# A change to a kernel

A Trainium2 kernel in Tile. Each change is traced through the code before it is run; then its result is given, and at the end why.

## The inputs

From the reference program:

~~~python
D_MODEL = 1024
BATCH = 1
SEQ = 256
DEPTH = 2
D_MIX = D_MODEL
SSD_INNER = D_MODEL // 2
SSD_HEAD_DIM = 64
SSD_HEADS = SSD_INNER // SSD_HEAD_DIM
SSD_GROUPS = 2
SSD_HEADS_PER_GROUP = SSD_HEADS // SSD_GROUPS
SSD_STATE = 64
SSD_CONV = 4
SSD_CHUNK = 128
SSD_CONV_DIM = SSD_INNER + 2 * SSD_GROUPS * SSD_STATE
DT_MIN = 0.001
DT_MAX = 0.1
MLA_HEADS = 4
MLA_Q_RANK = D_MODEL // 4
MLA_KV_RANK = D_MODEL // 8
MLA_NOPE = 64
MLA_ROPE = 32
MLA_V = 64
MLA_OUT = MLA_HEADS * MLA_V
MLA_SCALE = (MLA_NOPE + MLA_ROPE) ** -0.5
MLA_Q_BLOCK = 128
ROPE_THETA = 10000.0
GM_GROUPS = 4
GM_GROUP_DIM = 64
GM_WIDTH = GM_GROUPS * GM_GROUP_DIM
GM_CHUNK = 128
IN_SIZES = (SSD_INNER, SSD_INNER, SSD_GROUPS * SSD_STATE, SSD_GROUPS * SSD_STATE, SSD_HEADS,
            MLA_Q_RANK, MLA_KV_RANK, MLA_ROPE, GM_WIDTH, GM_WIDTH)
D_IN = sum(IN_SIZES)
D_FF = 2816
N_EXPERTS = 8
TOP_K = 2
DN_ALPHA = (2 * DEPTH) ** 0.25
DN_BETA = (8 * DEPTH) ** -0.25
LN_EPS = 1e-5
RMS_EPS = 1e-6
def setup_inputs(seed=0):
    out = dict(first_inputs(seed))
    for name, value in second_inputs(seed + 1).items():
        if name != "x":
            out[name + "_2"] = value
    return out
def setup_inputs(seed=0):
    import zlib
    import numpy as np
    out = dict(_drawn_inputs(seed))
    spreads = {}
    factors = {'ssd_conv_b': 3.813,
     'ssd_d': 4.956,
     'ssd_norm_w': 4.964,
     'mla_q_norm': 8.0,
     'mla_kv_norm': 8.0,
     'gm_ln_g': 8.0,
     'gm_ln_b': 8.0,
     'b_mod_2': 3.017,
     'norm_mix_2': 8.0,
     'moba_q_norm_2': 8.0,
     'moba_k_norm_2': 8.0,
     'moba_out_norm_2': 8.0,
     'diff_q_norm_2': 8.0,
     'diff_k_norm_2': 8.0,
     'diff_lambda_2': 4.617,
     'diff_subln_2': 8.0,
     'norm_ffn_2': 7.094}
    for name, (base, spread) in spreads.items():
        noise = np.random.default_rng([zlib.crc32(name.encode()), seed]).standard_normal(out[name].shape)
        drawn = base * np.exp(spread * noise) if base else spread * noise
        out[name] = __import__('jax').numpy.asarray(drawn.astype(out[name].dtype))
    for name, factor in factors.items():
        out[name] = (out[name] * factor).astype(out[name].dtype)
    return out
~~~

## The kernel

This version passes the check below. Parts that the changes do not touch are left out, as marked.

~~~python
import math
from contextlib import ExitStack, contextmanager
import numpy as np
import concourse.bass as bass
import concourse.tile as tile
from concourse import mybir
from concourse._compat import with_exitstack
F32 = mybir.dt.float32
F32R = mybir.dt.float32r
BF16 = mybir.dt.bfloat16
I32 = mybir.dt.int32
ACT = mybir.ActivationFunctionType
ALU = mybir.AluOpType
AX = mybir.AxisListType
PSUM = bass.MemoryType.PSUM
D = 1024
KD = 8
T = 256
FF = 2816
NE = 8
EPS_LN = 1e-5
EPS = 1e-6
ALPHA = (2 * 2) ** 0.25
MLA_SCALE = 96 ** -0.5
NEG = -1.0e30
C_ID, C_LE, C_LT, C_NEG, C_RT, C_COS, C_SIN, C_INV, C_IOTA, C_TIE, C_END = np.cumsum(
# ... lines 27 to 37 left out
    cos, sin = np.cos(ang), np.sin(ang)
    rt = np.ones((128, T), np.float32)
    rt[64:80], rt[80:96] = cos.T, cos.T
    rt[96:112], rt[112:128] = -sin.T, sin.T
    out[:, C_RT:C_COS] = rt
    out[:, C_COS:C_SIN] = cos.reshape(2, 128, 16).transpose(1, 0, 2).reshape(128, 32)
    out[:, C_SIN:C_INV] = sin.reshape(2, 128, 16).transpose(1, 0, 2).reshape(128, 32)
    out[:, C_INV:C_IOTA] = np.float32(500000.0) ** (-np.arange(0, 16, 2, dtype=np.float32) / np.float32(16))
    out[:, C_IOTA:C_TIE] = i[None, :]
    e = np.arange(8)
    out[:, C_TIE:C_END] = (e[None, :] < e[:, None]).reshape(1, 64)
    return out
class _Net:
    def __init__(self, ctx, tc, a, out):
        self.tc, self.nc, self.a, self.out = tc, tc.nc, a, out
        self.pools = {}
        self.ctx = ctx
        for name, bufs in (("const", 1), ("raw", 5), ("hi", 5), ("lo", 5), ("x", 3), ("h", 1),
                           ("t", 32), ("macc", 1), ("gate", 2), ("col", 10)):
            self.pools[name] = ctx.enter_context(tc.tile_pool(name=name, bufs=bufs))
        self.n = 0
    def tl(self, pool, shape, dt=F32, tag=None, bufs=None):
        self.n += 1
        kw = {} if bufs is None else {"bufs": bufs}
        return self.pools[pool].tile(shape, dt, name=f"{pool}{self.n}", tag=tag or pool, **kw)
    def sc(self, shape, dt=F32):
        b = int(np.prod(shape[1:])) * (2 if dt == BF16 else 4)
        pool = "t" if b <= 128 else "sh" if b <= 512 else "s1" if b <= 1088 else "s2" if b <= 2048 else "s4" if b <= 4096 else "s8"
        return self.tl(pool, shape, dt)
    @contextmanager
    def phase(self, **sizes):
        saved = dict(self.pools)
        with ExitStack() as st:
            for name, bufs in sizes.items():
                kw = {"space": PSUM} if name in ("pp", "pa", "ya") else {}
                self.pools[name] = st.enter_context(self.tc.tile_pool(name=name, bufs=bufs, **kw))
            yield
        self.pools = saved
    def ps(self, shape=(128, 512), dt=F32):
        self.n += 1
        return self.pools["pp"].tile(list(shape), dt, name=f"ps{self.n}", tag="pp")
    def acc(self):
        self.n += 1
        return self.pools["pa"].tile([128, 512], F32, name=f"pa{self.n}", tag="pa")
    def ya(self):
        self.n += 1
        return self.pools["ya"].tile([128, 512], F32, name=f"ya{self.n}", tag="ya")
    def raw(self, src):
        k, n = src.shape[1], src.shape[2]
        t = self.tl("raw", [128, 2048])
        v = t[:, :k * n].rearrange("p (k n) -> p k n", k=k)
        self.nc.sync.dma_start(out=v, in_=src)
        return v
    def split(self, v):
        k, n = v.shape[1], v.shape[2]
        H, L = [], []
        for z in range(0, k, k // 2):
            m = k // 2
            h = self.tl("hi", [128, 1024], F32R)[:, :m * n].rearrange("p (k n) -> p k n", k=m)
            l = self.tl("lo", [128, 1024], F32R)[:, :m * n].rearrange("p (k n) -> p k n", k=m)
            self.nc.scalar.copy(h, v[:, z:z + m])
            self.nc.vector.tensor_tensor(l, v[:, z:z + m], h.bitcast(F32), ALU.subtract)
            H += [h[:, j] for j in range(m)]
            L += [l[:, j] for j in range(m)]
        return H, L
    def wcol(self, w, c0, n=256):
        return self.split(self.raw(w.rearrange("(k p) n -> p k n", p=128)[:, :, c0:c0 + n]))
    def wrow(self, w, r0):
        return self.split(self.raw(w.rearrange("(k p) n -> p k n", p=128)[:, r0:r0 + 2, :]))
    def mm3(self, out, a, b, start, stop):
        mm = self.nc.tensor.matmul
        mm(out, lhsT=a[0], rhs=b[0], start=start, stop=False)
        mm(out, lhsT=a[0], rhs=b[1], start=False, stop=False)
        mm(out, lhsT=a[1], rhs=b[0], start=False, stop=stop)
    def mm(self, out, lhsT, rhs, start=True, stop=True):
        self.nc.tensor.matmul(out, lhsT=lhsT, rhs=rhs, start=start, stop=stop)
    def tr(self, out, in_):
        p = in_.shape[0]
        self.nc.tensor.transpose(out, in_, self.ident[:p, :p])
    def rsqrt(self, v, n):
        V = self.nc.vector
        vh = self.sc([128, n])
        V.tensor_scalar(vh, v, 0.5, None, ALU.mult)
        y = self.sc([128, n])
        V.tensor_scalar(y.bitcast(I32), v.bitcast(I32), -0.5, float(0x5F3759DF - 2 ** 31), ALU.mult, ALU.add)
        for _ in range(3):
            u = self.sc([128, n])
            if n == 1:
                V.scalar_tensor_tensor(u, y, vh[:, 0:1], y, ALU.mult, ALU.mult)
            else:
                V.tensor_tensor(u, y, y, ALU.mult)
                V.tensor_tensor(u, u, vh, ALU.mult)
            y2 = self.sc([128, n])
            V.scalar_tensor_tensor(y2, u, 1.5, y, ALU.subtract, ALU.mult)
            y = y2
        return y
    def evac_split(self, ps, hi, lo, A=None, B=None):
        S, V = self.nc.scalar, self.nc.vector
        if A is None:
            S.copy(hi, ps)
            V.tensor_tensor(lo, ps, hi.bitcast(F32), ALU.subtract)
            return
        if B is None:
            for j in range(2):
                S.activation(hi[:, j], ps[:, j], ACT.Copy, scale=A[j])
                V.scalar_tensor_tensor(lo[:, j], ps[:, j], A[j], hi[:, j].bitcast(F32), ALU.mult, ALU.subtract)
            return
        f = self.sc([128, 2, ps.shape[2]])
        S.activation(f[:, 0], ps[:, 0], ACT.Identity, bias=B[0], scale=A[0])
        V.tensor_scalar(f[:, 1], ps[:, 1], A[1], B[1], ALU.mult, ALU.add)
        S.copy(hi, f)
        V.tensor_tensor(lo, f, hi.bitcast(F32), ALU.subtract)
    def mod_src(self, key):
        l, s, name = key
        a = self.a
        j = {"shift": 0, "scale": 1, "gate": 2}[name]
        if l < 2:
            return a["ada_w"][l, s], a["ada_b"][l, s], j, 0
        return a["w_mod_2"][l - 2], a["b_mod_2"][l - 2], 3 * s + j, KD
    def mod_start(self, keys):
        self.modq = [k for k in keys if self.wanted is None or k in self.wanted]
        self.modpos = 0
    def fill(self, n):
        nc = self.nc
        V = nc.vector
        for _ in range(n):
# ... lines 164 to 166 left out
            w, b, j, c0 = self.mod_src(key)
            row = key[2] == "gate"
            if self.modpos == 0:
                self.modacc = self.tl("macc", [128, D])
# ... lines 171 to 177 left out
            c = self.csil[:, c0 + k:c0 + k + 1]
            if k == 0 and not row:
                V.tensor_scalar(acc, v, c, None, ALU.mult)
            else:
                V.scalar_tensor_tensor(acc, v, c, acc, ALU.mult, ALU.add)
            self.modpos += 1
            if self.modpos == KD:
                self.modpos = 0
                self.modq.pop(0)
                l, s, name = key
                if row:
                    g = self.tl("gate", [128, D])
                    for h in range(2):
                        p = self.ps()
# ... lines 192 to 206 left out
    def mod(self, l, s, name):
        assert (l, s, name) in self.mods, (l, s, name)
        return self.mods[(l, s, name)]
    def setup(self):
        nc, a = self.nc, self.a
        S, V = nc.scalar, nc.vector
# ... lines 213 to 233 left out
        def stack(tag, names, eng):
            r = self.sc([128, 128])
            q = 0
            for name in names:
                ap = a[name]
                n = int(np.prod(ap.shape)) // 128
                lead = " ".join("abc"[:len(ap.shape) - 1])
                eng.dma_start(out=r[q:q + n], in_=ap.rearrange(f"{lead} (k p) -> ({lead} k) p", p=128))
                self.off[name] = q
                q += n
            return r, q
        def columns(tag, r, q):
            p = self.ps()
            self.tr(p[:, 0:q], r[:q])
            c = self.tl("const", [128, q], tag=tag)
            V.tensor_copy(c, p[:, 0:q])
            return c
# ... lines 251 to 282 left out
    def lam_init(l):
        return 0.8 - 0.6 * math.exp(-0.3 * l)
    def c1(self, name, row):
        q = self.off[name] + row * KD
        return self.col1[:, q:q + KD]
    def rows(self, ap, n):
        t = self.sc([128, n])
        self.nc.gpsimd.dma_start(out=t, in_=ap.partition_broadcast(128))
        return t
    def load_x(self, src):
        x = self.tl("x", [128, 2, D])
        v = src.rearrange("(t p) d -> t p d", p=128)
        for t in range(2):
            self.nc.sync.dma_start(out=x[:, t], in_=v[t])
        return x
    def layer_norm(self, xr):
        V = self.nc.vector
        xn = self.tl("x", [128, 2, D])
        for t in range(2):
            st = self.sc([128, 2, 6])
            for h in range(2):
                V.bn_stats(st[:, h], xr[:, t, h * 512:(h + 1) * 512])
            mv = self.sc([128, 2])
            V.bn_aggr(mv, st)
            v = self.sc([128, 1])
            V.tensor_scalar(v, mv[:, 1:2], EPS_LN, None, ALU.add)
# ... lines 309 to 311 left out
    def rms_rows(self, x):
        S, V = self.nc.scalar, self.nc.vector
        xn = self.tl("x", [128, 2, D])
        for t in range(2):
            ss = self.sc([128, 1])
            S.activation(xn[:, t], x[:, t], ACT.Square, accum_out=ss)
            v = self.sc([128, 1])
            V.tensor_scalar(v, ss, 1.0 / D, EPS, ALU.mult, ALU.add)
            r = self.rsqrt(v, 1)
            V.tensor_scalar(xn[:, t], x[:, t], r, None, ALU.mult)
        return xn
    def affine(self, xn, g, b):
        V = self.nc.vector
        x = self.tl("x", [128, 2, D])
        gb = self.tl("raw", [128, 2048])
        for r, row in enumerate((g, b)):
            self.nc.sync.dma_start(out=gb[:, r * D:(r + 1) * D], in_=row.partition_broadcast(128))
        for t in range(2):
            V.tensor_tensor(x[:, t], xn[:, t], gb[:, 0:D], ALU.mult)
            V.tensor_tensor(x[:, t], x[:, t], gb[:, D:], ALU.add)
        return x
    def make_hf(self, xn, A, B):
        S, V = self.nc.scalar, self.nc.vector
# ... lines 335 to 345 left out
    def make_h(self, xn, A, B):
        hi = self.tl("h", [128, KD, T], F32R, tag="hh")
        lo = self.tl("h", [128, KD, T], F32R, tag="hl")
        for q in range(4):
            p = self.ps((128, 2, T))
            for t in range(2):
                for j in range(2):
                    k = 2 * q + j
                    self.tr(p[:, j, t * 128:(t + 1) * 128], xn[:, t, k * 128:(k + 1) * 128])
            s = slice(2 * q, 2 * q + 2)
            self.evac_split(p, hi[:, s], lo[:, s], [A[:, 2 * q + j:2 * q + j + 1] for j in range(2)],
                            [B[:, 2 * q + j:2 * q + j + 1] for j in range(2)])
        return hi, lo
    def ab(self, l, s, g=None, b=None):
        V = self.nc.vector
        sc, sh = self.mod(l, s, "scale"), self.mod(l, s, "shift")
        if g is None:
            return sc, sh
        A = self.tl("col", [128, KD])
        V.tensor_tensor(A, sc, g, ALU.mult)
        if b is None:
            return A, sh
        B = self.tl("col", [128, KD])
# ... lines 369 to 371 left out
    def resid_ln(self, get, x, gate):
        V = self.nc.vector
        xr = self.tl("x", [128, 2, D])
        for t in range(2):
            for h in range(2):
                s = slice(h * 512, (h + 1) * 512)
                V.tensor_tensor(xr[:, t, s], get(t, h), gate[:, s], ALU.mult)
            V.scalar_tensor_tensor(xr[:, t], x[:, t], ALPHA, xr[:, t], ALU.mult, ALU.add)
        return self.layer_norm(xr)
    def resid(self, get, x, gate):
        V = self.nc.vector
        xr = self.tl("x", [128, 2, D])
        for t in range(2):
            for h in range(2):
                s = slice(h * 512, (h + 1) * 512)
                V.tensor_tensor(xr[:, t, s], get(t, h), gate[:, s], ALU.mult)
            V.tensor_tensor(xr[:, t], x[:, t], xr[:, t], ALU.add)
        return xr
    def proj_nat(self, h, w, c0):
        W = self.wcol(w, c0)
        p = self.ps((128, 2, 256))
        for t in range(2):
            for k in range(KD):
                s = slice(t * 128, (t + 1) * 128)
                self.mm3(p[:, t], (h[0][:, k, s], h[1][:, k, s]), (W[0][k], W[1][k]), k == 0, k == KD - 1)
        return p
    def proj_tr(self, h, W, j, out):
        for k in range(KD):
            s = slice(j * 128, (j + 1) * 128)
            self.mm3(out, (W[0][k][:, s], W[1][k][:, s]), (h[0][:, k], h[1][:, k]), k == 0, k == KD - 1)
    def down(self, accs, blocks):
        mm = self.nc.tensor.matmul
        for t in range(2):
            s = slice(t * 128, (t + 1) * 128)
            for y, W, start, stop in blocks:
                for ia, ib in ((0, 0), (0, 1), (1, 0)):
                    for h in range(2):
                        mm(accs[t][h], lhsT=y[ia][:, s], rhs=W[ib][:, h * 512:(h + 1) * 512],
                           start=start and ia == 0 and ib == 0, stop=stop and ia == 1)
    def ffn(self, h, w1, w3, w2, fill):
        nc = self.nc
        S, V = nc.scalar, nc.vector
        accs = [[self.acc() for _ in range(2)] for _ in range(2)]
        nstep = FF // 256
        pend = []
        def flush():
            g, W, i = pend.pop(0)
            self.down(accs, [((g[0][:, j], g[1][:, j]), (W[0][j], W[1][j]), i == 0 and j == 0, i == nstep - 1 and j == 1)
                             for j in range(2)])
        for i in range(nstep):
            pss = []
            for w in (w1, w3):
                W = self.wcol(w, i * 256)
# ... lines 425 to 442 left out
    def mixer(self, l, h, fill):
        nc, a = self.nc, self.a
        S, V, G = nc.scalar, nc.vector, nc.gpsimd
# ... lines 446 to 450 left out
        wq = [self.sc([128, 4, 128]) for _ in range(2)]
        src = a["mla_w_qb"][l].rearrange("(k p) (h e) -> p k h e", p=128, h=4)
        for k in range(2):
            for d0, s0, n in ((0, 0, 96), (96, 80, 16), (112, 64, 16)):
                G.dma_start(out=wq[k][:, :, d0:d0 + n], in_=src[:, k, :, s0:s0 + n])
        wkv = self.sc([128, 4, 128])
        G.dma_start(out=wkv, in_=a["mla_w_kvb"][l].rearrange("p (h e) -> p h e", h=4))
# ... lines 458 to 471 left out
        for gi in range(3):
            W = self.wcol(w, 512 + 256 * gi)
# ... lines 474 to 509 left out
        sm = lambda: self.sc([128, 2, 8])
        ax, e, d, s, s2, pl, mx, dt = (sm() for _ in range(8))
        V.scalar_tensor_tensor(ax, dtx, -1.0, dtx, ALU.mult, ALU.max)
        S.activation(e, ax, ACT.Exp, scale=-1.0)
        V.tensor_scalar(d, e, 2.0, None, ALU.add)
        V.reciprocal(d, d)
        V.tensor_tensor(s, e, d, ALU.mult)
        V.tensor_tensor(s2, s, s, ALU.mult)
        V.tensor_scalar(pl, s2, 1.0 / 15, None, ALU.mult)
        for q in (13, 11, 9, 7, 5, 3):
            V.scalar_tensor_tensor(pl, pl, 1.0 / q, s2, ALU.add, ALU.mult)
        V.scalar_tensor_tensor(pl, pl, 1.0, s, ALU.add, ALU.mult)
        V.tensor_scalar(mx, dtx, 0.0, None, ALU.max)
# ... lines 523 to 554 left out
        self.mm(p, bn, xdd)
        st = self.sc([128, 512])
        S.copy(st, p)
        self.fill(fill)
        cb = self.sc([128, 2, 2, 128])
# ... lines 560 to 566 left out
        for c in range(2):
# ... lines 568 to 581 left out
            if c == 1:
                yo = self.sc([128, 512])
                for g in range(2):
                    p = self.ps()
                    r, q = slice(g * 64, g * 64 + 64), slice(g * 256, (g + 1) * 256)
                    self.mm(p[:, 0:256], cT[r, 128:256], st[r, q])
                    V.tensor_tensor(h64(yo[:, q]), h64(p[:, 0:256]), ecs[:, 4 * g:4 * g + 4].unsqueeze(2).to_broadcast([128, 4, 64]), ALU.mult)
                V.tensor_tensor(ys[c], ys[c], yo, ALU.add)
# ... lines 590 to 648 left out
        of = self.sc([128, 2, T])
# ... lines 650 to 654 left out
        for hd in range(4):
# ... lines 656 to 658 left out
            PT = self.probs_T(P)
            p = self.ps()
            hp = hd // 2
            self.mm(p[:, 0:T], vn[:, 0, hp * 128:(hp + 1) * 128], PT[:, 0:256], True, False)
            self.mm(p[:, 128:T], vn[:, 1, hp * 128:(hp + 1) * 128], PT[:, 256:384], False, True)
            q = slice((hd % 2) * 64, (hd % 2) * 64 + 64)
            S.copy(of[q, hp], p[q, 0:T])
# ... lines 666 to 723 left out
        for i, (r0, y) in enumerate(parts):
            W = self.wrow(wo, r0)
            self.down(accs, [((y[0][:, j], y[1][:, j]), (W[0][j], W[1][j]), i == 0 and j == 0, i == 3 and j == 1)
                             for j in range(2)])
        return lambda t, hh: accs[t][hh]
    def scores(self, qT, kT):
        p = self.acc()
        self.mm(p[:, 0:384], self.identb, self.maskb, True, False)
        self.mm(p[:, 0:128], qT[:, 0:128], kT[:, 0:128], False, False)
        self.mm(p[:, 128:384], qT[:, 128:256], kT[:, 0:256], False, True)
        return p
    def softmax(self, p, scale, scol, sm):
        S, V = self.nc.scalar, self.nc.vector
# ... lines 737 to 739 left out
        nb = self.sc([128, 2])
        if scol is None:
            V.tensor_scalar(nb, m, -scale, None, ALU.mult)
        else:
            V.scalar_tensor_tensor(nb, m, -1.0, scol, ALU.mult, ALU.mult)
        P = self.tl("P", [128, 384])
        for t, s in ((0, slice(0, 128)), (1, slice(128, 384))):
            S.activation(P[:, s], p[:, s], ACT.Exp, bias=nb[:, t:t + 1],
                         scale=scale if scol is None else scol[:, t:t + 1], accum_out=sm[:, t:t + 1])
        return P
    def probs_T(self, P):
        p = self.ps()
        for b in range(3):
            self.tr(p[:, b * 128:(b + 1) * 128], P[:, b * 128:(b + 1) * 128])
        PT = self.tl("P", [128, 384])
        self.nc.scalar.copy(PT, p[:, 0:384])
        return PT
    def route(self, xn, hf):
        nc, a = self.nc, self.a
        S, V, G = nc.scalar, nc.vector, nc.gpsimd
        wr = self.sc([128, KD, NE])
        G.dma_start(out=wr, in_=a["moe_router"][0].rearrange("(k p) e -> p k e", p=128))
        p = self.ps()
        for t in range(2):
            for k in range(KD):
                self.mm(p[:, t * 8:t * 8 + 8], hf[:, k, t * 128:(t + 1) * 128], wr[:, k], k == 0, k == KD - 1)
        L = self.sc([128, 2, NE])
        V.tensor_copy(L, p[:, 0:16].rearrange("p (t e) -> p t e", t=2))
        La = L[:, :, :, None].to_broadcast([128, 2, NE, NE])
        Lb = L[:, :, None, :].to_broadcast([128, 2, NE, NE])
        gt, eq = self.sc([128, 2, NE, NE]), self.sc([128, 2, NE, NE])
        V.tensor_tensor(gt, Lb, La, ALU.is_gt)
        V.tensor_tensor(eq, Lb, La, ALU.is_equal)
        tie = self.tie.rearrange("p (e f) -> p e f", e=NE)[:, None].to_broadcast([128, 2, NE, NE])
        V.tensor_tensor(eq, eq, tie, ALU.mult)
        V.tensor_tensor(gt, gt, eq, ALU.add)
        sel = self.sc([128, 2, NE])
        V.reduce_sum(sel, gt, axis=AX.X)
        V.tensor_scalar(sel, sel, 1.5, None, ALU.is_lt)
        m = self.sc([128, 2])
        V.reduce_max(m, L, axis=AX.X)
        gate = self.sc([128, 2, NE])
        V.tensor_tensor(gate, L, m.unsqueeze(2).to_broadcast([128, 2, NE]), ALU.subtract)
        S.activation(gate, gate, ACT.Exp)
        V.tensor_tensor(gate, gate, sel, ALU.mult)
        V.reduce_sum(m, gate, axis=AX.X)
        V.reciprocal(m, m)
        V.tensor_tensor(gate, gate, m.unsqueeze(2).to_broadcast([128, 2, NE]), ALU.mult)
        p = self.ps()
        self.mm(p[:, 0:8], self.tri_lt, sel[:, 0])
        self.mm(p[:, 8:16], self.ones, sel[:, 0], True, False)
        self.mm(p[:, 8:16], self.tri_lt, sel[:, 1], False, True)
        pos = self.sc([128, 2, NE])
        V.scalar_tensor_tensor(pos, p[:, 0:16].rearrange("p (t e) -> p t e", t=2), 1.0, sel, ALU.add, ALU.mult)
        V.tensor_scalar(pos, pos, -1.0, None, ALU.add)
        xh = self.tl("x", [128, 2, D], F32R)
        xl = self.tl("h", [128, 2, D], F32R, tag="hl")
        S.copy(xh, xn)
        V.tensor_tensor(xl, xn, xh.bitcast(F32), ALU.subtract)
        ysum = [[self.acc() for _ in range(2)] for _ in range(2)]
        for t in range(2):
            for h in range(2):
                self.mm(ysum[t][h].rearrange("p (q n) -> p q n", n=128), self.maskb[:, 128:256],
                        self.maskb[:, None, 128:256].to_broadcast([128, 4, 128]), True, False)
        p = self.ps()
        for t in range(2):
            self.mm(p[:, 0:8], self.ones, sel[:, t], t == 0, t == 1)
        cnt = self.sc([128, 1])
        V.reduce_max(cnt, p[:, 0:8], axis=AX.X)
        ci = self.sc([128, 1], I32)
        V.tensor_copy(ci, cnt)
        return pos, gate, xh, xl, ysum, ci
    def moe_over(self, st, A, B, MOE):
        pos, gate, xh, xl, ysum, ci = st
        most = self.nc.values_load(ci[0:1, 0:1], min_val=0, max_val=T)
        with self.tc.If(most > 128):
            if True:
                self.experts(128, pos, gate, xh, xl, A, B, ysum, self.granules(), False)
    def granules(self):
        a = self.a
        w1, w3, w2 = (a[n][0] for n in ("moe_w1", "moe_w3", "moe_w2"))
        order = []
        for e in range(NE):
            prev = None
            for f0 in [*range(0, FF, 512), FF]:
                n = min(512, FF - f0)
                if n:
                    kk = 2048 // n
                    for w in (w1[e], w3[e]):
                        wv = w.rearrange("(k p) n -> p k n", p=128)
                        order += [wv[:, k0:k0 + kk, f0:f0 + n] for k0 in range(0, KD, kk)]
                if prev is not None:
                    wv = w2[e].rearrange("(k p) n -> p k n", p=128)
                    order += [wv[:, k:k + 2] for k in range(prev // 128, f0 // 128, 2)]
                prev = f0
        return order
    def expert_in(self, base, es, pos, gate, xh, xl, A, B):
        S, V = self.nc.scalar, self.nc.vector
        P = self.sc([128, 2, 2, 128], F32R)
        for i, e in enumerate(es):
            for t in range(2):
                V.tensor_scalar(P[:, t, i], self.iota, float(base), pos[:, t, e:e + 1], ALU.add, ALU.is_equal)
        if base or es[0] % 4 == 0:
            hi, lo = (self.tl("xe", [128, KD, 2, 128], F32R, tag=t) for t in ("xeh", "xel"))
        else:
            hi, lo = self.tl("h", [128, KD, 2, 128], F32R, tag="hh"), self.tl("x", [128, KD, 2, 128], F32R)
        PT, gs = [], []
        yield hi, lo, PT, gs
        f3 = lambda ap: ap.rearrange("p k i s -> p k (i s)")
        for q in range(4):
            p = self.ps((128, 2, 256))
            for j in range(2):
                k = 2 * q + j
                for t in range(2):
                    for i, x in enumerate((xh, xl)):
                        self.mm(p[:, j], x[:, t, k * 128:(k + 1) * 128], P[:, t].rearrange("p i s -> p (i s)"),
                                t == 0 and i == 0, t == 1 and i == 1)
            s = slice(2 * q, 2 * q + 2)
            f = self.sc([128, 2, 256])
            for j in range(2):
                c = slice(2 * q + j, 2 * q + j + 1)
                S.activation(f[:, j], p[:, j], ACT.Identity, bias=B[:, c], scale=A[:, c])
            S.copy(f3(hi[:, s]), f)
            V.tensor_tensor(f3(lo[:, s]), f, f3(hi[:, s]).bitcast(F32), ALU.subtract)
            yield
        for i, e in enumerate(es):
            p = self.ps()
            for t in range(2):
                self.mm(p[:, 256:257], P[:, t, i].bitcast(F32), gate[:, t, e:e + 1], t == 0, t == 1)
            for t in range(2):
                self.tr(p[:, t * 128:(t + 1) * 128], P[:, t, i].bitcast(F32))
            pt = self.sc([128, T], F32R)
            S.copy(pt, p[:, 0:T])
            PT.append(pt)
            g = self.sc([128, 1])
            V.tensor_copy(g, p[:, 256:257])
            gs.append(g)
            yield
    def experts(self, base, pos, gate, xh, xl, A, B, ysum, order, last, ready=()):
        nc = self.nc
        S, V = nc.scalar, nc.vector
        mm = nc.tensor.matmul
        order = list(order)
        ready = list(ready)
        def weights():
            src = order.pop(0)
            if ready:
                return ready.pop(0)()
            return self.split(self.raw(src))
        blocks = [(f, min(512, FF - f)) for f in range(0, FF, 512)]
        new = lambda e: self.expert_in(base, (e, e + 1), pos, gate, xh, xl, A, B)
        nxt, got = new(0), None
        for e in range(NE):
            i = e % 2
            if i == 0:
                got = got or next(nxt)
                for _ in nxt:
                    pass
                hi, lo, PT, gs = got
                nxt = new(e + 2) if e + 2 < NE else iter(())
                got = None
            ya = [self.ya() for _ in range(2)]
            def down(prev, b0):
                g, f0 = prev
                W = weights()
                for b in range(2):
                    k = f0 // 128 + b0 + b
                    for ia, ib in ((0, 0), (0, 1), (1, 0)):
                        for h in range(2):
                            mm(ya[h], lhsT=g[ia][:, b0 + b], rhs=W[ib][b][:, h * 512:(h + 1) * 512],
                               start=k == 0 and ia == 0 and ib == 0, stop=k == FF // 128 - 1 and ia == 1)
            prev = None
            for f0, n in blocks:
                pss = []
                for w in range(2):
                    p = self.ps()
                    kk = 2048 // n
                    for k0 in range(0, KD, kk):
                        W = weights()
                        for k in range(k0, k0 + kk):
                            self.mm3(p[:, 0:n], (hi[:, k, i], lo[:, k, i]), (W[0][k - k0], W[1][k - k0]), k == 0, k == KD - 1)
                    pss.append(p)
                sa = self.sc([128, 512])
                S.activation(sa[:, 0:n], pss[0][:, 0:n], ACT.Silu)
                g = self.sc([128, 512])
                V.tensor_tensor(g[:, 0:n], sa[:, 0:n], pss[1][:, 0:n], ALU.mult)
                if prev is not None:
                    down(prev, 0)
                p = self.ps((128, 4, 128))
                nb = n // 128
                for b in range(nb):
                    self.tr(p[:, b], g[:, b * 128:(b + 1) * 128])
                gh, gl = self.sc([128, 4, 128], F32R), self.sc([128, 4, 128], F32R)
                S.copy(gh[:, 0:nb], p[:, 0:nb])
                V.tensor_tensor(gl[:, 0:nb], p[:, 0:nb], gh[:, 0:nb].bitcast(F32), ALU.subtract)
                if prev is not None:
                    down(prev, 2)
                    if f0 != 512 and not base:
                        got = got or next(nxt, None)
                        next(nxt, None)
                prev = (gh, gl), f0
            down(prev, 0)
            yh, yl = self.sc([128, 2, 512], F32R), self.sc([128, 2, 512], F32R)
            for h in range(2):
                S.activation(yh[:, h], ya[h], ACT.Copy, scale=gs[i])
                V.scalar_tensor_tensor(yl[:, h], ya[h], gs[i], yh[:, h].bitcast(F32), ALU.mult, ALU.subtract)
            for t in range(2):
                for h in range(2):
                    s = slice(t * 128, (t + 1) * 128)
                    self.mm(ysum[t][h], PT[i][:, s], yh[:, h], False, False)
                    self.mm(ysum[t][h], PT[i][:, s], yl[:, h], False, last and e == NE - 1)
    def rope_setup(self):
        nc, a = self.nc, self.a
        S, V, G = nc.scalar, nc.vector, nc.gpsimd
        pi = self.sc([128, 2], I32)
        G.dma_start(out=pi, in_=a["positions_2"].rearrange("b (t p) -> p (b t)", p=128))
        pf = self.sc([128, 2])
        V.tensor_copy(pf, pi)
# ... lines 958 to 962 left out
        MAGIC = 1.5 * 2.0 ** 23
        two_pi = 2 * math.pi
        def rnd(dst, src, unit):
            V.tensor_scalar(dst, src, 1.0 / unit, MAGIC, ALU.mult, ALU.add)
            V.tensor_scalar(dst, dst, MAGIC, None, ALU.subtract)
        def sub_round(x):
            n = sm()
            V.tensor_scalar(n, x, MAGIC, MAGIC, ALU.add, ALU.subtract)
            V.tensor_tensor(x, x, n, ALU.subtract)
# ... lines 972 to 1012 left out
    def attn2(self, l, h, fill):
        nc, a = self.nc, self.a
        S, V, G = nc.scalar, nc.vector, nc.gpsimd
# ... lines 1016 to 1040 left out
        def project(u):
            moba = u < 2
            b0 = (0 if moba else 1536) + (u % 2) * 256
            qk = [self.sc([128, 2, 256]) for _ in range(2)]
            ssq = self.sc([128, 2, 2, 4])
            pq = self.proj_nat(h, w, b0)
            sq = self.sc([128, 2, 256])
            S.activation(sq, pq, ACT.Square)
            V.reduce_sum(ssq[:, 0], sq.rearrange("p t (h d) -> p t h d", d=64), axis=AX.X)
            S.copy(qk[0], pq)
            pk = self.proj_nat(h, w, b0 + 512)
            sq = self.sc([128, 2, 256])
            S.activation(sq, pk, ACT.Square)
# ... lines 1054 to 1063 left out
            for i in range(2):
# ... lines 1065 to 1070 left out
                V.tensor_tensor(x[:, :, :, 0:16], m1, m2, ALU.add)
            pv = self.proj_nat(h, w, b0 + 1024)
            v = self.sc([128, 2, 256])
            S.copy(v, pv)
# ... lines 1075 to 1088 left out
        def attend(u, qkT, v, scol):
# ... lines 1090 to 1097 left out
            for hd in range(4):
                if moba:
                    PT = self.probs_T(Ps[hd])
                    vs = slice(hd * 64, (hd + 1) * 64)
                else:
# ... lines 1103 to 1111 left out
                    PT = self.probs_T(P0)
                    vs = slice((hd // 2) * 128, (hd // 2 + 1) * 128)
                self.mm(po[:, 0, vs], PT[:, 0:128], v[:, 0, vs])
                self.mm(po[:, 1, vs], PT[:, 128:256], v[:, 0, vs], True, False)
                self.mm(po[:, 1, vs], PT[:, 256:384], v[:, 1, vs], False, True)
            nh, dh = (4, 64) if moba else (2, 128)
            sq = self.sc([128, 2, 256])
            S.activation(sq, po, ACT.Square)
            hv = lambda ap: ap.rearrange("p t (h d) -> p t h d", d=dh)
            ms = self.sc([128, 2, nh])
            V.reduce_sum(ms, hv(sq), axis=AX.X)
            if moba:
                s2 = self.sc([128, 2, 4])
                sv = sums.rearrange("p h t -> p t h")
                V.scalar_tensor_tensor(s2, sv, EPS, sv, ALU.mult, ALU.mult)
                V.scalar_tensor_tensor(ms, ms, 1.0 / dh, s2, ALU.mult, ALU.add)
            else:
                V.tensor_scalar(ms, ms, 1.0 / dh, EPS, ALU.mult, ALU.add)
            ro = self.rsqrt(ms.rearrange("p t h -> p (t h)"), 2 * nh).rearrange("p (t h) -> p t h", t=2)
            on = self.sc([128, 2, 256])
            V.tensor_tensor(hv(on), hv(po), ro.unsqueeze(3).to_broadcast([128, 2, nh, dh]), ALU.mult)
            p = self.ps((128, 2, T))
            for j in range(2):
                for t in range(2):
                    self.tr(p[:, j, t * 128:(t + 1) * 128], on[:, t, j * 128:(j + 1) * 128])
            yh, yl = (self.tl("y", [128, 2, T], F32R) for _ in range(2))
            gcol = cc("moba_out_norm_2" if moba else "diff_subln_2")
            self.evac_split(p, yh, yl, [gcol, gcol])
            return yh, yl
        us = [project(0)]
        ys = []
        for u in range(4):
            if u < 3:
                us.append(project(u + 1))
            ys.append(attend(u, *us[u]))
            self.fill(fill)
        accs = [[self.acc() for _ in range(2)] for _ in range(2)]
        for u, y in enumerate(ys):
            W = self.wrow(wo, 2 * u)
            self.down(accs, [((y[0][:, j], y[1][:, j]), (W[0][j], W[1][j]), u == 0 and j == 0, u == 3 and j == 1)
                             for j in range(2)])
        return lambda t, hh: accs[t][hh]
    def run(self, first=0, last=8, x_in=None):
        a, nc = self.a, self.nc
        FFN = dict(s2=12, mraw=4, pp=4, pa=4)
        MIX = dict(sh=5, s1=9, s2=18, P=4, mraw=2, pp=4, pa=4)
        ROUTE = dict(sh=4, s1=2, s2=4)
        MOE = dict(xe=1, s1=4, s2=10, s4=2)
        ATT = dict(sh=5, s1=3, s2=13, P=4, y=8, mraw=2, pp=4, pa=4)
        SC, SH, GA = "scale", "shift", "gate"
        plan = {
            0: [(0, 0, SC), (0, 0, SH)],
            1: [(0, 0, GA), (0, 1, SC), (0, 1, SH)],
            2: [(0, 1, GA), (1, 0, SC), (1, 0, SH), (1, 0, GA), (1, 1, SC), (1, 1, SH)],
            3: [(1, 1, GA), (2, 0, SC), (2, 0, SH)],
            5: [(2, 0, GA), (2, 1, SC), (2, 1, SH), (2, 1, GA)],
            6: [(3, 0, SC), (3, 0, SH), (3, 1, SC), (3, 1, SH)],
            7: [(3, 0, GA), (3, 1, GA)],
        }
        self.mods = {}
        self.wanted = None
        if (first, last) != (0, 8):
            self.wanted = {((s - 1) // 2, (s - 1) % 2, n) for s in range(max(first, 1), last + 1) for n in (SC, SH, GA)}
            pre = [k for s in range(max(first, 1)) for k in plan.get(s, [])]
            plan = dict(plan)
            plan[0] = pre
        self.modq = []
        with self.phase(sh=12, s1=1, s2=3, mraw=8, pp=4, pa=4):
            self.early = True
            setup = self.setup()
            next(setup)
            self.mod_start(plan[0])
            x = self.load_x(x_in if x_in is not None else a["x"])
            xn, g, b, x_rows = x, None, None, None
            if first == 0:
                xn = self.layer_norm(x)
            self.fill(1000)
            for _ in setup:
                pass
            if first == 0:
                g, b = self.c1("ln0_g", 0), self.c1("ln0_b", 0)
                x_rows = (a["ln0_g"], a["ln0_b"])
            self.rope_setup()
            self.early = False
        for s in range(max(first, 1), min(last, 4) + 1):
            l, i = (s - 1) // 2, (s - 1) % 2
            with self.phase(**(MIX if i == 0 else FFN if l == 0 else dict(pp=2, ya=2, pa=4))):
                A, B = self.ab(l, i, g, b)
                if s == 4:
                    with self.phase(**ROUTE):
                        hf = self.make_hf(xn, A, B)
                        x = self.affine(xn, *x_rows) if x_rows is not None else x
                        st = self.route(xn, hf)
                    with self.phase(**MOE):
                        self.moe_over(st, A, B, MOE)
                        ysum = st[4]
                        self.experts(0, *st[:4], A, B, ysum, self.granules(), True)
                    get = lambda t, hh: ysum[t][hh]
                else:
                    h = self.make_h(xn, A, B)
                    if x_rows is not None:
                        x = self.affine(xn, *x_rows)
                    self.mod_start(plan.get(s, []))
                    if i == 0:
                        get = self.mixer(l, h, 2)
                    else:
                        get = self.ffn(h, a["ffn_w1"][0], a["ffn_w3"][0], a["ffn_w2"][0], 5)
                xn = self.resid_ln(get, x, self.mod(l, i, "gate"))
                g, b = self.c1("post_ln_g", s - 1), self.c1("post_ln_b", s - 1)
                x_rows = (a["post_ln_g"][l, i], a["post_ln_b"][l, i])
        if first < 5:
            x = self.affine(xn, *x_rows)
        for s in range(max(first, 5), last + 1):
            l, i = (s - 5) // 2, (s - 5) % 2
            with self.phase(**(FFN if i else ATT)):
                A, B = self.ab(2 + l, i, self.c1("norm_ffn_2" if i else "norm_mix_2", l))
                xn = self.rms_rows(x)
                h = self.make_h(xn, A, B)
                self.mod_start(plan.get(s, []))
                if i == 0:
                    get = self.attn2(l, h, 8)
                else:
                    get = self.ffn(h, a["w_gate_2"][l], a["w_up_2"][l], a["w_down_2"][l], 3)
                x = self.resid(get, x, self.mod(2 + l, i, "gate"))
        v = self.out.rearrange("(t p) d -> t p d", p=128)
        for t in range(2):
            nc.sync.dma_start(out=v[t], in_=x[:, t])
@with_exitstack
def kernel_body(ctx: ExitStack, tc: tile.TileContext, a: dict, out: bass.AP):
    _Net(ctx, tc, a, out).run()
_INS = [
    "x", "c", "ln0_g", "ln0_b", "ada_w", "ada_b", "post_ln_g", "post_ln_b", "w_in", "ssd_conv_w", "ssd_conv_b",
    "ssd_dt_bias", "ssd_a_log", "ssd_d", "ssd_norm_w", "mla_q_norm", "mla_w_qb", "mla_kv_norm", "mla_w_kvb",
    "gm_ln_g", "gm_ln_b", "gm_w_s", "gm_b_s", "w_out", "ffn_w1", "ffn_w3", "ffn_w2", "moe_router", "moe_w1",
    "moe_w3", "moe_w2", "c_2", "positions_2", "w_mod_2", "b_mod_2", "norm_mix_2", "w_in_2", "moba_q_norm_2",
    "moba_k_norm_2", "moba_out_norm_2", "diff_q_norm_2", "diff_k_norm_2", "diff_lambda_2", "diff_subln_2",
    "w_out_2", "norm_ffn_2", "w_gate_2", "w_up_2", "w_down_2",
]
def kernel(**inputs):
    import concourse.bacc as _bacc
    from concourse.bass_utils import run_bass_kernel_spmd as _run
    nc = _bacc.Bacc("TRN2", target_bir_lowering=False, num_devices=1)
    arrays = {f"in_{name}_dram": np.ascontiguousarray(inputs[name]) for name in _INS}
    arrays["in_consts_dram"] = _consts()
    aps = {
        name[3:-5]: nc.dram_tensor(name, v.shape, mybir.dt.from_np(v.dtype), kind="ExternalInput").ap()
# ... lines 1258 to 1260 left out
    out = nc.dram_tensor("out_0_dram", (1, T, D), F32, kind="ExternalOutput").ap()
# ... lines 1262 to 1266 left out
~~~

## The check

Each version is built for the chip and then run in the instruction-level simulator with its race detector on. The run must end, and the outputs must be finite and agree with the reference within bounds. A version can fail by a data race, a semaphore race, a deadlock, NaN or inf, wrong values, a read of memory that it has not written, or a refusal by the build. The simulator fills memory that was never written with NaN and refuses most reads of bytes that still belong to an earlier tile. Tile gives a tile its slot at its first write; tiles of one tag take their slots in the order in which the code first writes them, while other ready work may be reordered; a deadlock over slots is found when the kernel is built.

## Change 1, to the kernel above

~~~diff
--- before.py
+++ after.py
@@ -809,12 +809,11 @@
         ci = self.sc([128, 1], I32)
         V.tensor_copy(ci, cnt)
         return pos, gate, xh, xl, ysum, ci
-    def moe_over(self, st, A, B, MOE):
+    def moe_over(self, st, A, B):
         pos, gate, xh, xl, ysum, ci = st
         most = self.nc.values_load(ci[0:1, 0:1], min_val=0, max_val=T)
         with self.tc.If(most > 128):
-            if True:
-                self.experts(128, pos, gate, xh, xl, A, B, ysum, self.granules(), False)
+            self.experts(128, pos, gate, xh, xl, A, B, ysum, self.granules(), False)
     def granules(self):
         a = self.a
         w1, w3, w2 = (a[n][0] for n in ("moe_w1", "moe_w3", "moe_w2"))
@@ -883,9 +882,8 @@
         ready = list(ready)
         def weights():
             src = order.pop(0)
-            if ready:
-                return ready.pop(0)()
-            return self.split(self.raw(src))
+            v = ready.pop(0) if ready else self.raw(src)
+            return v if isinstance(v, tuple) else self.split(v)
         blocks = [(f, min(512, FF - f)) for f in range(0, FF, 512)]
         new = lambda e: self.expert_in(base, (e, e + 1), pos, gate, xh, xl, A, B)
         nxt, got = new(0), None
@@ -1203,9 +1201,12 @@
                         x = self.affine(xn, *x_rows) if x_rows is not None else x
                         st = self.route(xn, hf)
                     with self.phase(**MOE):
-                        self.moe_over(st, A, B, MOE)
+                        order = self.granules()
+                        ready = [self.raw(src) for src in order[:5]]
+                        ready = [self.split(v) for v in ready[:2]] + ready[2:] + [self.raw(order[5])]
+                        self.moe_over(st, A, B)
                         ysum = st[4]
-                        self.experts(0, *st[:4], A, B, ysum, self.granules(), True)
+                        self.experts(0, *st[:4], A, B, ysum, order, True, ready)
                     get = lambda t, hh: ysum[t][hh]
                 else:
                     h = self.make_h(xn, A, B)
~~~

### Trace

1. The diff, hunk by hunk.
 - `moe_over` loses its `MOE` argument and the `if True:`; the body under `tc.If(most > 128)` is the same call.
 - `weights()` now takes an entry of `ready` as data: a tuple is an already split weight, anything else is a raw view to split.
 - In `run`, before the If, six granules are prepared: five `raw` tiles, two splits (tags `hi`, `lo`), then a sixth `raw`. The last `experts` call receives `order` and `ready`. No PSUM tile, new pool or new size is involved.

2. Call signatures. `self.moe_over(st, A, B)` matches the new definition, and `MOE` is no longer named inside it. `experts(0, *st[:4], A, B, ysum, order, True, ready)` binds base, pos, gate, xh, xl, A, B, ysum, order, last, ready. `st[4]` is still `ysum`. The call under the If leaves `ready=()`, so every weight there goes through `self.raw(src)`. Nothing is mis-bound.

3. Does `ready` match the order in which weights are asked for? `granules()` for e=0: at f0=0, n=512, kk=4, two entries of w1 (k 0:4, 4:8) and two of w3. At f0=512 there are two more of w1, two of w3, then w2 rows. So order[0..3] are w1a, w1b, w3a, w3b of block 0, and order[4], order[5] are w1a, w1b of block 512. `experts` asks for w=0 k0=0,4, then w=1 k0=0,4, then block 512 w=0. `weights()` pops `order` each call, also when `ready` serves it. After six calls, order[6] is next (w3, block 512, k 0:4). A middle trip: `down(prev, 0)` after block 512 gets order[8], the w2 rows 0:2 for prev=0. In the last block n=256 and kk=8, one entry each for w1 and w3, then two w2 pairs for prev=2048; the closing `down(prev, 0)` gets the one pair from `range(20, 22, 2)`. The sequences agree.

4. The list itself: `ready[:2]` are split, `ready[2:]` are views 2, 3, 4, and `self.raw(order[5])` is last, giving indices 0 to 5. `split` ends in `return H, L`, a tuple. `raw` returns a rearranged access pattern with `.shape`, which `split` takes as before. Each view is [128, 4, 512] and each half is m=2, n=512, 1024 floats, exactly the `hi`/`lo` tile. In `W[0][k - k0]` the list has four entries. Shapes close.

5. Slots before the If. `raw` has 5. r0..r4 fill them; an earlier `gb` from `affine` frees its slot once its vector reads are done, and those reads need none of r0..r4. r5 is first written after the splits of r0 and r1 in the code, whose copy and subtract free two slots. r5 takes one. The two splits take 4 of 5 `hi` and 4 of 5 `lo`; no matmul need run for that. Held over the If: four `raw` (r2..r5), four `hi`, four `lo`. One slot of each tag is left.

6. Can the body of the If live on one slot of each? Each `split` makes two `hi` tiles, h0 and h1, and two `lo` tiles. The second copy `self.nc.scalar.copy(h, v[:, z:z + m])` finds four slots held by `ready` and the fifth by h0. It needs h0 to be released, and h0's last readers are matmuls that the code writes after this copy. Taken strictly in code order this would be a deadlock, so the readers need a closer look.

7. For n=512, k0=0: k=0,1 use W[.][0], W[.][1], both in h0/l0. k=2,3 use h1/l1. The matmuls of k=0,1 need `hi`, `lo` of the expert input, PSUM tile p, h0 and l0. None needs h1 or anything later on ScalarE or VectorE. They are on TensorE, in code order ahead of k=2, so they are ready work that may be scheduled while the h1 copy lacks a slot. After them h0 and l0 are released, h1 and l1 take the slots, and k=2,3 follow. First-write order within each tag stays h0, h1.

8. The remaining granules in the body. For k0=4, h0 of the next granule waits on k=2,3 of this one: a chain, no cycle. For n=256, m=4, so k=0..3 use the first half and k=4..7 the second. In `down`, m=1: b=0 uses only W[ib][0] and b=1 only W[ib][1]; the order is b outermost, so the first half is finished before the second is needed. At no point does a first-half matmul wait on a second-half tile. `raw` with one slot: the next load waits for both halves of the current split, and these finish by the chain above. This is slow, yet every wait has a supplier.

9. Do other tags close a cycle with this? `pp` has 2: pss[0] and pss[1] are filled by the chain, freed by `Silu` and the product, then the transposes take one. With base=128, `if f0 != 512 and not base` keeps the next pair's `expert_in` out of the block loop; it is drained at i==0, after the earlier expert's matmuls in the code. `xe` has one buffer per tag and its next write follows all readers of the last pair. `ready` holds nothing in `pp`, `ya`, `xe` or `s2`. No cycle is visible.

10. Are held data safe across the If? r2..r5 and the four hi/lo pairs are still read after it, so their releases come after it, and the body cannot receive their slots. Whether or not the branch is taken, those bytes stay. The DMAs that fill r2..r5 are awaited by the splits after the If through Tile's own waits. The Trainium skill's page on DMA says that sharing a queue does not order a dependent transfer and a completion semaphore is needed; here no DMA reads what another wrote, and slot reuse goes through tracked releases.

11. After the If. w1a and w1b use the split pairs directly. Splitting r2 needs two `hi`; one is free and the matmuls of granules 0 and 1 free more. order[6] needs one `raw`, and one is free already. `expert_in` for e=0 runs on other tags. In PSUM the start/stop flags follow k as before, and the `ysum` chain is unaltered, with `last` True only in this call.

12. Operands: the added operations are the existing sync DMA into SBUF, the ScalarE copy to F32R and the VectorE subtract, all in SBUF. Pool sizes do not grow.

13. Weighing: the riskiest new access is the second-half `hi` write inside the If with one free slot; it is closed by the loop `for k in range(k0, k0 + kk)` and by `for b in range(2)`, which use up the first half alone. Values and weight order agree. What remains is how the builder treats tiles held over a conditional block. The forecast is that the version passes.

Verdict before the run: it passes the check (chance of passing: 79 in 100).

### Result

The version deadlocked.

~~~text
DeadlockException: Deadlock detected!
Tile mraw4922_21156 (needed by I-21157, InstDMACopy from kernel.py::177) is waiting for a slot of tag 'mraw' of pool 'mraw' (bufs=2); all of that tag's slots are held by mraw4920_21150, mraw4921_21153.
Tile macc4919_21149 (needed by I-21152, InstTensorScalarPtr from kernel.py::180) is waiting for a slot of tag 'macc' of pool 'macc' (bufs=1); all of that tag's slots are held by macc4825_20752.
Tile raw1154_5731 (needed by I-5646, BassTileConditionalBlock from kernel.py::815) is waiting for a slot of tag 'raw' of pool 'raw' (bufs=5); only 4 of that tag's slots are held (by raw1122_5608, raw1123_5610, raw1124_5612, raw1133_5630), but this control-flow block can't start until as many are free as its body uses.
If the tiles on a line above must be live at the same time, raise bufs= for their tag or give some of them another tag.
  line 1263, in kernel: with tile.TileContext(nc) as tc:
~~~

## Trying a fix

The message's third line says that the If at line 815 wants more free `raw` slots than the one left: four of five are held by raw1122, 1123, 1124 and 1133. These are r2 to r5; the two splits' eight tile names lie between 1124 and 1133. Their readers are splits written after the If, whose new `hi` and `lo` tiles must be first written after those of the body; the body takes `raw` from the same pool, so neither can go first. The prefetch before `self.moe_over(st, A, B)` sets this off. Trace steps 6 to 8 let slots pass one by one; the block needs its slots free at its start. `hi` and `lo`, four of five held, have the same slip. The `mraw` and `macc` lines concern later work, likely stalled behind. The body needs its own `raw`, `hi` and `lo`; dropping the prefetch would undo the change.

~~~diff
--- before.py
+++ after.py
@@ -1201,9 +1201,10 @@
                         x = self.affine(xn, *x_rows) if x_rows is not None else x
                         st = self.route(xn, hf)
+                    order = self.granules()
+                    ready = [self.raw(src) for src in order[:5]]
+                    ready = [self.split(v) for v in ready[:2]] + ready[2:] + [self.raw(order[5])]
+                    with self.phase(raw=1, hi=2, lo=2, xe=1, s1=2, s2=4, s4=2):
+                        self.moe_over(st, A, B)
                     with self.phase(**MOE):
-                        order = self.granules()
-                        ready = [self.raw(src) for src in order[:5]]
-                        ready = [self.split(v) for v in ready[:2]] + ready[2:] + [self.raw(order[5])]
-                        self.moe_over(st, A, B)
                         ysum = st[4]
                         self.experts(0, *st[:4], A, B, ysum, order, True, ready)
~~~

The body now shares no `raw`, `hi` or `lo` slot with the held weights. Its counts close in code order: one load, two halves, two `pt`, and four `s2` for the previous pair, `sa` and `g`. The new phase takes 58 KiB per partition, against 48 KiB for `MOE`; by the printed sizes `MIX` and `ATT` take about 61 KiB, so space likely holds. Left-out tile sizes and the reuse of this space after the If remain the risk. Chance of passing: 80 in 100.

The patched version passed the check.

The run confirms that the build can place the If once the body has its own `raw`, `hi` and `lo`. Whether the branch under `most > 128` was taken in the simulator is not shown, and the patched version was not run on a chip. The patch cures the fault and keeps the prefetch. It leaves the body fewer slots: `raw=1`, `hi=2`, `lo=2`, `s1=2` and `s2=4`. The message names only `raw` at the If, and the need for separate `hi` and `lo` was not tested alone. "by the printed sizes" is not fully so: the tile size of `mraw` is left out.

## Why change 1 failed

The deciding rule is the message's own: a conditional block "can't start until as many are free as its body uses". Slots held by tiles that the body does not use and that are read after the block cannot count towards that. Before the change, no weight tile was prefetched ahead of `self.moe_over` and kept for the experts after it, so the same body could start with the whole tag.

On a chip. The build stops while the instructions are being ordered, so no program exists and nothing reaches a chip.

The trace in hindsight. Step 5 counted correctly: four `raw`, four `hi`, four `lo` held, "One slot of each tag is left." Steps 6 to 8 then asked "Can the body of the If live on one slot of each?" and answered with a chain of releases inside the body, ending "every wait has a supplier". That assumed, unchecked, that the body can start on one free slot and pass slots along one instruction at a time, as code outside an If does. The block is entered as a unit and needs its slots free beforehand, so the chain never starts. Step 9's "No cycle is visible" rests on the same chain. Step 13 repeated the error when it called the second-half `hi` write "closed by the loop".

Step 13 named "how the builder treats tiles held over a conditional block" as open, yet forecast a pass. Step 11 reasoned about slots after the If, a point never reached.

To carry over. When a change holds tiles across a Tile If, compare the free slots of each tag at entry, with those that the body's own tiles already hold, with what the whole body uses (at most the tag's `bufs`), and check whether the other holders can be released without work ordered after the block. Releases inside the body let its tiles follow one another through a slot, as `raw=1` in the patch shows, but they do not make up for slots that must be free before the block starts.
